# A change to a kernel

A Trainium2 kernel in Tile for eight cores. Each change is traced through the code before it is run; then its result is given, and at the end why.

## The inputs

From the reference program:

~~~python
D_MODEL = 1024
BATCH = 1
SEQ = 256
DEPTH = 1
D_MIX = D_MODEL
N_MIXERS = 4
GROUP_W = D_MIX // N_MIXERS
CONF_KERNEL = 31
CONF_GROUPS = 4
GN_EPS = 1e-5
SCONV_KERNEL = 3
ATT_HEADS = 4
HEAD_DIM = GROUP_W // ATT_HEADS
MOBA_BLOCK = 256
MOBA_TOP_K = 3
Q_BLOCK = 128
LRU_BLOCKS = 4
LRU_BLOCK_W = GROUP_W // LRU_BLOCKS
LRU_CONV = 4
LRU_C = 8.0
D_FF = 4 * D_MODEL
RMS_EPS = 1e-6
CONF_COLS = 2 * GROUP_W
SC_COLS = 3 * GROUP_W
ATT_COLS = 3 * GROUP_W
LRU_COLS = 2 * GROUP_W
IN_COLS = CONF_COLS + SC_COLS + ATT_COLS + LRU_COLS
kernel_name = "hybrid_parallel_groups_moba_rglru_conv"
_drawn_inputs = setup_float32
def setup_float32(seed: int = 0) -> dict:
    key = jax.random.key(0)
    ks = jax.random.split(key, 24)
    f32 = jnp.float32
    def nrm(k, shape, scale):
        return jax.random.normal(k, shape, f32) * scale
    def gain(k, shape):
        return 1.0 + 0.05 * jax.random.normal(k, shape, f32)
    u = jax.random.uniform(ks[20], (DEPTH, GROUP_W), f32, 0.9, 0.999)
    base = u ** (1.0 / LRU_C)
    lru_lam = jnp.log(base) - jnp.log1p(-base)
    return {
        "x": jax.random.normal(ks[0], (BATCH, SEQ, D_MODEL), f32),
        "pre_mix_g": gain(ks[1], (DEPTH, D_MODEL)),
        "w_in": nrm(ks[2], (DEPTH, D_MODEL, IN_COLS), D_MODEL ** -0.5),
        "conf_dw_w": nrm(ks[3], (DEPTH, CONF_KERNEL, GROUP_W), CONF_KERNEL ** -0.5),
        "conf_dw_b": nrm(ks[4], (DEPTH, GROUP_W), 0.02),
        "conf_gn_g": gain(ks[5], (DEPTH, GROUP_W)),
        "conf_gn_b": nrm(ks[6], (DEPTH, GROUP_W), 0.02),
        "sconv_w": nrm(ks[7], (DEPTH, SCONV_KERNEL, GROUP_W), SCONV_KERNEL ** -0.5),
        "lru_conv_w": nrm(ks[8], (DEPTH, LRU_CONV, GROUP_W), LRU_CONV ** -0.5),
        "lru_conv_b": nrm(ks[9], (DEPTH, GROUP_W), 0.02),
        "lru_wa": nrm(ks[10], (DEPTH, LRU_BLOCKS, LRU_BLOCK_W, LRU_BLOCK_W), LRU_BLOCK_W ** -0.5),
        "lru_ba": nrm(ks[11], (DEPTH, GROUP_W), 0.02),
        "lru_wx": nrm(ks[12], (DEPTH, LRU_BLOCKS, LRU_BLOCK_W, LRU_BLOCK_W), LRU_BLOCK_W ** -0.5),
        "lru_bx": nrm(ks[13], (DEPTH, GROUP_W), 0.02),
        "lru_lam": lru_lam,
        "w_out": nrm(ks[14], (DEPTH, D_MIX, D_MODEL), D_MIX ** -0.5),
        "post_mix_g": gain(ks[15], (DEPTH, D_MODEL)),
        "pre_mlp_g": gain(ks[16], (DEPTH, D_MODEL)),
        "mlp_w1": nrm(ks[17], (DEPTH, D_MODEL, D_FF), D_MODEL ** -0.5),
        "mlp_w2": nrm(ks[18], (DEPTH, D_FF, D_MODEL), D_FF ** -0.5),
        "post_mlp_g": gain(ks[19], (DEPTH, D_MODEL)),
    }
def setup_float32(seed=0):
    import zlib
    import numpy as np
    out = dict(_drawn_inputs(seed))
    spreads = {}
    factors = {'conf_dw_b': 3.614, 'conf_gn_b': 7.267, 'lru_ba': 59.076, 'lru_bx': 35.296}
    for name, (base, spread) in spreads.items():
        noise = np.random.default_rng([zlib.crc32(name.encode()), seed]).standard_normal(out[name].shape)
        drawn = base * np.exp(spread * noise) if base else spread * noise
        out[name] = __import__('jax').numpy.asarray(drawn.astype(out[name].dtype))
    for name, factor in factors.items():
        out[name] = (out[name] * factor).astype(out[name].dtype)
    return out
def setup_inputs():
    return {k: jnp.asarray(v).astype(jnp.bfloat16) for k, v in setup_float32(0).items()}
~~~

## The kernel

This version passes the check below. Lines that stand in the diff are not repeated here, as marked.

~~~python
import concourse.bass as bass
from concourse import mybir
from concourse.libnrt import ArmIdentity
E = mybir.EngineType
AF = mybir.ActivationFunctionType
OP = mybir.AluOpType
AX = mybir.AxisListType
BF = mybir.dt.bfloat16
F32 = mybir.dt.float32
GROUPS = [list(range(8))]
_RANK = [ArmIdentity(k, n=128).logical % 8 for k in range(128)]
ALIKE = [x for x in range(1, 128) if all(_RANK[k] == _RANK[k ^ x] for k in range(128))]
ARM_ENGINES = [E.PE, E.DVE, E.Activation, E.Pool, E.SP]
NEG = -1.0e30
def input_shard_spec():
    a8 = ("core_a", "core_b", "hbm")
    g4 = ("core_a", "core_b")
    vec = (None, g4)
    return {
        "w_in": (None, None, "hbm"),
        "conf_dw_w": (None, None, g4), "conf_dw_b": vec, "conf_gn_g": vec, "conf_gn_b": vec,
        "sconv_w": (None, None, g4), "lru_conv_w": (None, None, g4), "lru_conv_b": vec,
        "lru_wa": (None, g4, None, None), "lru_ba": vec, "lru_wx": (None, g4, None, None),
        "lru_bx": vec, "lru_lam": vec,
        "mlp_w1": (None, None, a8), "mlp_w2": (None, a8, None),
    }
def kernel(tc, ins, outs):
    nc = tc.nc
    V, S, P, T, SY = nc.vector, nc.scalar, nc.gpsimd, nc.tensor, nc.sync
    x = ins["x"][0]
    w_in = ins["w_in"][0]
    with tc.sbuf_pool(name="sb", bufs=1) as sb, tc.psum_pool(name="ps", bufs=1) as pp:
        def st(name, shape, dt=BF):
            return sb.tile(shape, dt, name=name)
        bank = [pp.tile([128, 512], F32, name=f"bank{i}") for i in range(8)]
        def pbf(i):
            return bank[i][:].bitcast(BF)
        xt = st("xt", [128, 2, 1024])
        wt = st("wt", [128, 8, 320])
        wo = st("wo", [128, 8, 1024])
        w1 = st("w1", [128, 8, 512])
# ... lines 42 to 73 stand in the diff
        ub = st("ub", [128, 256])
        uc = st("uc", [128, 256])
        zb = st("zb", [128, 288])
# ... lines 77 to 82 stand in the diff
        f3 = st("f3", [128, 128], F32)
        f4 = st("f4", [128, 128], F32)
        f5 = st("f5", [128, 128], F32)
        h0 = st("h0", [128, 128], F32)
        hc = st("hc", [128, 1], F32)
        tr = st("tr", [128, 128])
        ti = st("ti", [128, 128])
        xc = st("xc", [128, 128])
        gs = st("gs", [128, 128])
        g1 = st("g1", [128, 128])
# ... lines 93 to 100 stand in the diff
        ka = st("ka", [128, 256])
        pe_ = st("pexp", [128, 384])
        pt = st("ptT", [128, 384])
        vv = st("vv", [128, 2, 64])
        nm = st("nm", [128, 2], F32)
# ... lines 106 to 130 stand in the diff
            P.dma_start(out=gall[:, i, :], in_=ins[nme][0].rearrange("(j f) -> j f", j=4))
        wov = ins["w_out"][0].rearrange("(s m g c) d -> s m g c d", s=2, m=2, g=4)
        for g_ in range(4):
            for s_ in range(2):
                SY.dma_start(out=wo[0:64, 2 * g_ + s_, :], in_=wov[s_, 0, g_])
                SY.dma_start(out=wo[64:128, 2 * g_ + s_, :], in_=wov[s_, 1, g_])
        w1v = ins["mlp_w1"][0].rearrange("(k p) f -> p k f", p=128)
        w2v = ins["mlp_w2"][0].rearrange("(k p) f -> p k f", p=128)
        for k in range(0, 8, 2):
            SY.dma_start(out=w1[:, k:k + 2, :], in_=w1v[:, k:k + 2, :])
# ... lines 141 to 412 stand in the diff
            cc.wait_inc(s4_, inc, acquire=[oall[:]])
        out = outs[0][0].rearrange("(r t) (j f) -> j t r f", r=8, j=4)
        for j in range(4):
            (SY if j % 2 == 0 else S).dma_start(out=out[j], in_=oall[32 * j:32 * j + 32])
~~~

## The check

Each version is built for the chip and then run in the instruction-level simulator with its race detector on. The run must end, and the outputs must be finite and agree with the reference within bounds. A version can fail by a data race, a semaphore race, a deadlock, NaN or inf, wrong values, a read of memory that it has not written, or a refusal by the build. The simulator fills memory that was never written with NaN and refuses most reads of bytes that still belong to an earlier tile. Tile gives a tile its slot at its first write; tiles of one tag take their slots in the order in which the code first writes them, while other ready work may be reordered; a deadlock over slots is found when the kernel is built.

## Change 1, to the kernel above

~~~diff
--- before.py
+++ after.py
@@ -42,32 +42,38 @@
         w2 = st("w2", [128, 4, 1024])
         hT = st("hT", [128, 8, 256])
         sqj = st("sqj", [128, 1024])
+        sqk = st("sqk", [128, 1024])
         ident = st("ident", [128, 128])
-        ones = st("ones", [128, 128])
-        ones2 = st("ones2", [128, 256])
+        ones = st("ones", [128, 256])
         tri = st("tri", [128, 128])
         rows = st("rows", [8, 128])
         gcol = st("gcol", [128, 8], F32)
         ss = st("ss", [128, 2], F32)
-        lnv = st("lnv", [128, 2], F32)
+        mhalf = st("mhalf", [128, 2], F32)
+        ss2 = st("ss2", [128, 1], F32)
         rst = st("rst", [128, 2], F32)
         diag = st("diag", [128, 2, 128])
         rbc = st("rbc", [128, 256], F32)
         y = st("y", [128, 256])
         yr = st("yr", [128, 8, 32])
         xres = st("xres", [128, 256])
-        gpm = st("gpm", [128, 256])
-        gpl = st("gpl", [128, 256])
-        gpo = st("gpo", [128, 256])
-        bsel = st("bsel", [128, 128])
+        xg = st("xg", [128, 256])
+        gpm = st("gpm", [128, 256], F32)
+        gpl = st("gpl", [128, 256], F32)
+        gpo = st("gpo", [128, 256], F32)
+        gp2 = st("gp2", [128, 256], F32)
+        gall = st("gall", [4, 3, 256])
+        gsel = st("gsel", [4, 128])
+        msel = st("msel", [128, 32], F32)
+        bsel = st("bsel", [128, 128], F32)
         rsel = st("rsel", [128, 2, 32])
         epsn = st("epsn", [128, 1], F32)
-        epsg = st("epsg", [128, 1], F32)
         crow = st("crow", [64, 64])
+        lamc = st("lamc", [64, 1])
         ccol = st("ccol", [128, 64], F32)
-        ctap = st("ctap", [128, 32], F32)
+        ctap = st("ctap", [128, 32])
         cmat = st("cmat", [128, 64])
-        vmat = st("vmat", [128, 128])
+        hsel = st("hsel", [128, 2])
         lconv = st("lconv", [128, 16, 64])
         sdiag = st("sdiag", [128, 3, 64])
         ua = st("ua", [128, 256])
@@ -77,6 +83,8 @@
         th = st("th", [128, 256])
         sq = st("sq", [128, 128])
         bc = st("bc", [128, 4], F32)
+        gv = st("gv", [128, 2], F32)
+        gr = st("gr", [128, 2], F32)
         f0 = st("f0", [128, 128], F32)
         f1 = st("f1", [128, 128], F32)
         f2 = st("f2", [128, 128], F32)
@@ -93,8 +101,6 @@
         g2 = st("g2", [128, 128])
         g3 = st("g3", [128, 128])
         gg = st("gg", [128, 128])
-        gall = st("gall", [4, 3, 256])
-        gsel = st("gsel", [4, 128])
         wld = st("wld", [64, 2, 64])
         wab = st("wab", [128, 2, 128])
         qa = st("qa", [128, 256])
@@ -106,25 +112,34 @@
         sm = st("sm", [128, 2], F32)
         rsm = st("rsm", [128, 2], F32)
         sp = st("sp", [128, 4], F32)
+        dmy = st("dmy", [128, 2], F32)
+        def warm(n, w=256):
+            for _ in range(n):
+                T.matmul(bank[7][:, 0:w], lhsT=ones[:, 0:128], rhs=ones[:, 0:w], start=True, stop=True)
         V.memset(ones[:], 1.0)
-        V.memset(ones2[:], 1.0)
         V.memset(crow[:], 0.0)
+        V.memset(dmy[:], 1.0)
         SY.dma_start(out=xt[:, 0, :], in_=x[0:128, :])
-        S.dma_start(out=xt[:, 1, :], in_=x[128:256, :])
+        SY.dma_start(out=xt[:, 1, :], in_=x[128:256, :])
+        S.dma_start(out=lamc[:], in_=ins["lru_lam"][0].unsqueeze(1))
         S.dma_start(out=rows[:], in_=ins["pre_mix_g"][0].rearrange("(k p) -> k p", p=128))
         S.dma_start(out=crow[0:31, :], in_=ins["conf_dw_w"][0])
         S.dma_start(out=crow[40:44, :], in_=ins["lru_conv_w"][0])
+        S.activation(dmy[:, 0:1], dmy[:, 0:1], AF.Ln)
         pid = SY.partition_id()
-        wk = w_in.rearrange("(k p) (i f) -> p k i f", p=128, i=5)
+        wk = w_in.rearrange("(k p) f -> p k f", p=128)
         wtv = wt[:].rearrange("p k (i f) -> p k i f", i=5)
-        for i in range(5):
-            SY.dma_start(out=wtv[:, :, i], in_=wk[:, :, i, bass.ds((pid // 2) * 64, 64)])
-        P.affine_select(out=ident[:], in_=ones[:], pattern=[[-1, 128]], compare_op=OP.is_equal,
+        base = (pid // 2) * 64
+        first = base + (pid % 2) * 768
+        second = base + (1 - pid % 2) * 768
+        for i, off in enumerate((first, first + 256, second, second + 256, base + 512)):
+            SY.dma_start(out=wtv[:, :, i], in_=wk[:, :, bass.ds(off, 64)])
+        P.affine_select(out=ident[:], in_=ones[:, 0:128], pattern=[[-1, 128]], compare_op=OP.is_equal,
                         fill=0.0, base=0, channel_multiplier=1)
         P.dma_start(out=crow[36:39, :], in_=ins["sconv_w"][0])
         P.dma_start(out=wld[:, 0, :], in_=ins["lru_wa"][0, 0])
         P.dma_start(out=wld[:, 1, :], in_=ins["lru_wx"][0, 0])
-        for i, nme in ((47, "lru_lam"), (44, "lru_conv_b"), (45, "lru_ba"), (46, "lru_bx"), (32, "conf_dw_b"),
+        for i, nme in ((44, "lru_conv_b"), (45, "lru_ba"), (46, "lru_bx"), (32, "conf_dw_b"),
                        (33, "conf_gn_g"), (34, "conf_gn_b")):
             P.dma_start(out=crow[i:i + 1, :], in_=ins[nme][:, :])
         for i, nme in enumerate(["post_mix_g", "pre_mlp_g", "post_mlp_g"]):
@@ -141,272 +156,304 @@
         for k in range(4):
             SY.dma_start(out=w2[:, k, :], in_=w2v[:, k, :])
         V.memset(epsn[:], 1e-6)
-        V.memset(epsg[:], 1e-5)
-        for _ in range(14):
-            T.matmul(bank[7][:, 256:512], lhsT=ones[:], rhs=ones2[:], start=True, stop=True)
-        for aid in tc.SwitchCoreId(ARM_ENGINES, n=128, alike=ALIKE):
+        V.memset(mhalf[:], -0.5)
+        V.memset(zb[:], 0.0)
+        warm(13)
+        for aid in tc.SwitchCoreId([E.PE, E.DVE, E.Activation, E.Pool], n=128, alike=ALIKE):
             r = aid.logical % 8
             g, kind = r // 2, r % 2
-            co = g * 64
-            T.transpose(pbf(5)[:, 0:8], rows[:], ident[0:8, 0:8])
-            V.tensor_copy(gcol[:], pbf(5)[:, 0:8])
-            for hh in range(2):
-                T.transpose(pbf(6)[hh * 64:hh * 64 + 64, 0:64], crow[:], ident[0:64, 0:64])
-            V.tensor_copy(ccol[:], pbf(6)[:, 0:64])
             if kind == 0:
                 V.memset(cmat[:], -1.0 / 64)
                 V.tensor_tensor(cmat[0:64, :], cmat[0:64, :], ident[0:64, 0:64], op=OP.add)
                 V.tensor_tensor(cmat[64:128, :], cmat[64:128, :], ident[64:128, 64:128], op=OP.add)
-                V.memset(vmat[:], 0.0)
-                V.memset(vmat[0:64, 0:64], 1.0 / 64)
-                V.memset(vmat[64:128, 64:128], 1.0 / 64)
+                V.memset(hsel[:], 0.0)
+                V.memset(hsel[0:64, 0:1], 1.0 / 64)
+                V.memset(hsel[64:128, 1:2], 1.0 / 64)
                 V.memset(ctap[:], 0.0)
+                S.activation(dmy[:, 1:2], dmy[:, 1:2], AF.Tanh)
+            else:
+                lo_ = slice(0, 64)
+                V.tensor_scalar(sp[lo_, 0:1], lamc[:], -1.0, None, op0=OP.mult)
+                V.tensor_tensor(sp[lo_, 1:2], lamc[:], sp[lo_, 0:1], op=OP.min)
+                S.activation(sp[lo_, 2:3], sp[lo_, 1:2], AF.Exp)
+                S.activation(sp[lo_, 2:3], sp[lo_, 2:3], AF.Ln, bias=1.0)
+                V.tensor_scalar(sp[lo_, 0:1], sp[lo_, 0:1], 0.0, None, op0=OP.max)
+                V.tensor_tensor(sp[lo_, 3:4], sp[lo_, 2:3], sp[lo_, 0:1], op=OP.add)
+                for hh in range(2):
+                    q = slice(hh * 64, hh * 64 + 64)
+                    V.tensor_scalar(sp[q, 0:1], sp[lo_, 3:4], 4.0, None, op0=OP.mult)
+                    V.tensor_scalar(sp[q, 1:2], sp[lo_, 3:4], -4.0, None, op0=OP.mult)
+                P.memset(tri[:], 0.0)
+                P.affine_select(out=tri[:], in_=tri[:], pattern=[[-1, 128]], compare_op=OP.is_ge,
+                                fill=NEG, base=0, channel_multiplier=1)
+                P.memset(qa[64:65, :], 1.0)
+                P.iota(ka[64:65, :], pattern=[[1, 256]], base=0, channel_multiplier=0,
+                       allow_small_or_imprecise_dtypes=True)
+                P.tensor_scalar(ka[64:65, :], ka[64:65, :], 2.0 ** (-2.0 * (g + 1)), None, op0=OP.mult)
+                V.memset(wab[:], 0.0)
+            T.transpose(pbf(5)[:, 0:8], rows[:], ident[0:8, 0:8])
+            V.tensor_copy(gcol[:], pbf(5)[:, 0:8])
+            S.activation(sqj[:], xt[:, 0, :], AF.Square, accum_out=ss[:, 0:1])
+            V.scalar_tensor_tensor(sqk[:, 0:512], xt[:, 1, 0:512], 1.0, xt[:, 1, 0:512], op0=OP.mult, op1=OP.mult,
+                                   accum_out=ss[:, 1:2])
+            for t in range(2):
+                for k in range(8):
+                    b, o = k // 4, (k % 4) * 256
+                    T.transpose(pbf(b)[:, o + t * 128:o + t * 128 + 128], xt[:, t, k * 128:(k + 1) * 128], ident[:])
+            for k in range(8):
+                b, o = k // 4, (k % 4) * 256
+                if k % 2 == 0:
+                    V.tensor_scalar(hT[:, k, :], pbf(b)[:, o:o + 256], gcol[:, k:k + 1], None, op0=OP.mult)
+                else:
+                    S.activation(hT[:, k, :], pbf(b)[:, o:o + 256], AF.Copy, scale=gcol[:, k:k + 1])
+            S.activation(sqj[:, 0:512], xt[:, 1, 512:1024], AF.Square, accum_out=ss2[:])
+            for j in range(4):
+                T.matmul(bank[7][32 * j:32 * j + 32, 256:512], lhsT=ident[:, 32 * (r % 4):32 * (r % 4) + 32],
+                         rhs=xt[:, r // 4, 256 * j:256 * j + 256], start=True, stop=True, tile_position=(0, 32 * j))
+            for hh in range(2):
+                T.transpose(pbf(6)[hh * 64:hh * 64 + 64, 0:64], crow[:], ident[0:64, 0:64])
+            V.tensor_tensor(ss[:, 1:2], ss[:, 1:2], ss2[:], op=OP.add)
+            P.tensor_scalar(rst[:], ss[:], 1.0 / 1024, 1e-6, op0=OP.mult, op1=OP.add)
+            P.tensor_tensor(rst[:], rst[:], mhalf[:], op=OP.pow)
+            V.tensor_copy(ccol[:], pbf(6)[:, 0:64])
+            lo = 64 if kind == 0 else 0
+            psA, psB, ps3 = bank[2][:, 0:256], bank[3][:, 0:256], bank[4][64:128, 0:256]
+            for k in range(8):
+                T.matmul(psA, lhsT=wt[:, k, 0:128], rhs=hT[:, k, :], start=k == 0, stop=k == 7)
+            for t in range(2):
+                V.tensor_scalar(diag[:, t, :], ident[:], rst[:, t:t + 1], None, op0=OP.mult)
+                T.matmul(bank[5][:, t * 128:t * 128 + 128], lhsT=ones[:, 0:128], rhs=diag[:, t, :], start=True, stop=True)
+            V.tensor_copy(rbc[:], bank[5][:, 0:256])
+            for k in range(8):
+                T.matmul(psB, lhsT=wt[:, k, 128:256], rhs=hT[:, k, :], start=k == 0, stop=k == 7)
+            if kind == 0:
+                for k in range(8):
+                    T.matmul(ps3, lhsT=wt[:, k, 256:320], rhs=hT[:, k, :], start=k == 0, stop=k == 7)
+            else:
+                for t in range(2):
+                    for k in range(8):
+                        T.matmul(bank[4][:, t * 64:t * 64 + 64], lhsT=hT[:, k, t * 128:t * 128 + 128],
+                                 rhs=wt[:, k, 256:320], start=k == 0, stop=k == 7)
+            if kind == 0:
+                V.tensor_tensor(ua[:], psA, rbc[:], op=OP.mult)
                 V.tensor_scalar(ctap[0:64, 0:31], ccol[0:64, 0:31], 0.5, None, op0=OP.mult)
                 V.tensor_scalar(ctap[64:128, 0:30], ccol[64:128, 1:31], 0.5, None, op0=OP.mult)
-                for i in range(16):
-                    V.tensor_scalar(lconv[:, i, :], cmat[:], ctap[:, 2 * i:2 * i + 1], None, op0=OP.mult)
-                for i in range(3):
-                    V.tensor_scalar(sdiag[64:128, i, :], ident[64:128, 64:128], ccol[64:128, 36 + i:37 + i],
-                                    None, op0=OP.mult)
+                V.tensor_tensor(lconv[:], cmat[:].unsqueeze(1).to_broadcast([128, 16, 64]),
+                                ctap[:].rearrange("p (i two) -> p i two", two=2)[:, :, 0:1].to_broadcast([128, 16, 64]),
+                                op=OP.mult)
+                S.activation(th[0:64, :], ua[64:128, :], AF.Tanh, scale=0.5)
+                V.scalar_tensor_tensor(zb[0:64, 30:286], th[0:64, :], 1.0, ua[0:64, :], op0=OP.add, op1=OP.mult)
+                V.tensor_copy(zb[64:128, 29:285], zb[0:64, 30:286])
                 V.tensor_scalar(sq[0:64, 0:1], ccol[0:64, 32:33], 1.0, None, op0=OP.mult)
                 for hh in range(2):
                     T.matmul(bank[7][hh * 64:hh * 64 + 64, 0:1], lhsT=cmat[0:64, :], rhs=sq[0:64, 0:1],
                              start=True, stop=True)
                 V.tensor_copy(bc[:, 0:1], bank[7][:, 0:1])
                 V.tensor_scalar(bc[:, 1:3], ccol[:, 33:35], 0.5, None, op0=OP.mult)
-                V.memset(zb[:], 0.0)
-            else:
-                for i in range(2):
-                    V.tensor_scalar(lconv[0:64, i, :], ident[0:64, 0:64], ccol[0:64, 40 + 2 * i:41 + 2 * i], None, op0=OP.mult)
-                    V.tensor_scalar(lconv[64:128, i, :], ident[64:128, 64:128], ccol[64:128, 41 + 2 * i:42 + 2 * i], None,
-                                    op0=OP.mult)
-                V.tensor_scalar(sp[:, 0:1], ccol[:, 47:48], -1.0, None, op0=OP.mult)
-                V.tensor_tensor(sp[:, 1:2], ccol[:, 47:48], sp[:, 0:1], op=OP.min)
-                S.activation(sp[:, 2:3], sp[:, 1:2], AF.Exp)
-                S.activation(sp[:, 2:3], sp[:, 2:3], AF.Ln, bias=1.0)
-                V.tensor_scalar(sp[:, 0:1], sp[:, 0:1], 0.0, None, op0=OP.max)
-                V.tensor_tensor(sp[:, 2:3], sp[:, 2:3], sp[:, 0:1], op=OP.add)
-                V.tensor_scalar(sp[:, 0:1], sp[:, 2:3], 4.0, None, op0=OP.mult)
-                V.tensor_scalar(sp[:, 1:2], sp[:, 2:3], -4.0, None, op0=OP.mult)
-                V.tensor_scalar(bc[:, 0:2], ccol[:, 45:47], 0.5, None, op0=OP.mult)
-                V.memset(zb[:], 0.0)
-                V.memset(wab[:], 0.0)
-                for hh in range(2):
-                    q = slice(hh * 64, hh * 64 + 64)
-                    V.tensor_copy(wab[q, :, q], wld[:])
-                V.memset(tri[:], 0.0)
-                P.affine_select(out=tri[:], in_=tri[:], pattern=[[-1, 128]], compare_op=OP.is_ge,
-                                fill=NEG, base=0, channel_multiplier=1)
-                V.memset(qa[64:65, :], 1.0)
-                P.iota(ka[64:65, :], pattern=[[1, 256]], base=0, channel_multiplier=0,
-                       allow_small_or_imprecise_dtypes=True)
-                V.tensor_scalar(ka[64:65, :], ka[64:65, :], 2.0 ** (-2.0 * (g + 1)), None, op0=OP.mult)
-            for t in range(2):
-                S.activation(sqj[:], xt[:, t, :], AF.Square, accum_out=ss[:, t:t + 1])
-            for k in range(8):
-                b, o = k // 4, (k % 4) * 256
-                for t in range(2):
-                    T.transpose(pbf(b)[:, o + t * 128:o + t * 128 + 128], xt[:, t, k * 128:(k + 1) * 128], ident[:])
-                if k % 2 == 0:
-                    V.tensor_scalar(hT[:, k, :], pbf(b)[:, o:o + 256], gcol[:, k:k + 1], None, op0=OP.mult)
-                else:
-                    S.activation(hT[:, k, :], pbf(b)[:, o:o + 256], AF.Copy, scale=gcol[:, k:k + 1])
-            S.activation(lnv[:], ss[:], AF.Ln, scale=1.0 / 1024, bias=epsn[:])
-            S.activation(rst[:], lnv[:], AF.Exp, scale=-0.5)
-            for t in range(2):
-                V.tensor_scalar(diag[:, t, :], ident[:], rst[:, t:t + 1], None, op0=OP.mult)
-                T.matmul(bank[5][:, t * 128:t * 128 + 128], lhsT=ones[:], rhs=diag[:, t, :], start=True, stop=True)
-            V.tensor_copy(rbc[:], bank[5][:, 0:256])
-            for j in range(4):
-                T.matmul(bank[7][32 * j:32 * j + 32, 0:256], lhsT=ident[:, 32 * (r % 4):32 * (r % 4) + 32],
-                         rhs=xt[:, r // 4, 256 * j:256 * j + 256], start=True, stop=True, tile_position=(0, 32 * j))
-            S.copy(xres[:], bank[7][:, 0:256])
-            ps1, ps2 = bank[2][:, 0:256], bank[3][:, 0:256]
-            for k in range(8):
-                T.matmul(ps1, lhsT=wt[:, k, 0:128], rhs=hT[:, k, :], start=k == 0, stop=k == 7)
-            for k in range(8):
-                T.matmul(ps2, lhsT=wt[:, k, 192:320], rhs=hT[:, k, :], start=k == 0, stop=k == 7)
-            lo = 64 if kind == 0 else 0
-            ps3 = bank[4][lo:lo + 64, 0:256]
-            for k in range(8):
-                T.matmul(ps3, lhsT=wt[:, k, 128:192], rhs=hT[:, k, :], start=k == 0, stop=k == 7)
-            if kind == 0:
-                V.tensor_tensor(ua[:], ps1, rbc[:], op=OP.mult)
-                S.activation(th[0:64, :], ua[64:128, :], AF.Tanh, scale=0.5)
-                V.scalar_tensor_tensor(zb[0:64, 30:286], th[0:64, :], 1.0, ua[0:64, :], op0=OP.add, op1=OP.mult)
-                V.tensor_copy(zb[64:128, 29:285], zb[0:64, 30:286])
-                V.tensor_tensor(ub[64:128, :], ps2[0:64, :], rbc[0:64, :], op=OP.mult)
-                V.tensor_tensor(uc[64:128, :], ps2[64:128, :], rbc[64:128, :], op=OP.mult)
-                V.memset(qa[64:128, 0:2], 0.0)
-                V.tensor_tensor(th[64:128, :], ub[64:128, :], uc[64:128, :], op=OP.mult)
+                for i in range(3):
+                    V.tensor_scalar(sdiag[64:128, i, :], ident[64:128, 64:128], ccol[64:128, 36 + i:37 + i],
+                                    None, op0=OP.mult)
                 for i in range(16):
                     for hh in range(2):
                         T.matmul(bank[0][hh * 64:hh * 64 + 64, 0:128], lhsT=lconv[:, i, :],
                                  rhs=zb[:, 2 * i + 128 * hh:2 * i + 128 * hh + 128], start=i == 0, stop=i == 15)
                 psc = bank[0][:, 0:128]
+                V.tensor_tensor(ub[64:128, :], psB[0:64, :], rbc[0:64, :], op=OP.mult)
+                V.tensor_tensor(uc[64:128, :], psB[64:128, :], rbc[64:128, :], op=OP.mult)
+                V.tensor_tensor(th[64:128, :], ub[64:128, :], uc[64:128, :], op=OP.mult)
+                S.activation(sq[:], psc, AF.Square, bias=bc[:, 0:1])
+                T.matmul(bank[1][:, 0:2], lhsT=sq[:], rhs=hsel[:], start=True, stop=True)
+                V.tensor_scalar(gv[:], bank[1][:, 0:2], 1e-5, None, op0=OP.add)
+                P.tensor_tensor(gr[:], gv[:], mhalf[:], op=OP.pow)
                 pss = bank[6][64:128, 0:256]
                 T.matmul(pss, lhsT=sdiag[64:128, 2, :], rhs=th[64:128, :], start=True, stop=False)
                 T.matmul(bank[6][64:128, 1:256], lhsT=sdiag[64:128, 1, :], rhs=th[64:128, 0:255], start=False, stop=False)
                 T.matmul(bank[6][64:128, 2:256], lhsT=sdiag[64:128, 0, :], rhs=th[64:128, 0:254], start=False, stop=True)
+                for hh in range(2):
+                    V.tensor_scalar(diag[:, hh, :], ident[:], gr[:, hh:hh + 1], None, op0=OP.mult)
+                    T.matmul(bank[5][hh * 64:hh * 64 + 64, 0:128], lhsT=ones[:, 0:64], rhs=diag[:, hh, :],
+                             start=True, stop=True)
+                S.activation(f1[:], psc, AF.Identity, bias=bc[:, 0:1])
+                V.tensor_tensor(f2[:], f1[:], bank[5][:, 0:128], op=OP.mult)
+                S.activation(f3[:], f2[:], AF.Tanh, scale=bc[:, 1:2], bias=bc[:, 2:3])
+                V.tensor_scalar(f4[:], f2[:], bc[:, 1:2], bc[:, 2:3], op0=OP.mult, op1=OP.add)
                 V.tensor_tensor(ub[64:128, :], ps3, rbc[64:128, :], op=OP.mult)
                 V.tensor_tensor(y[64:128, :], pss, ub[64:128, :], op=OP.mult)
-                S.activation(sq[:], psc, AF.Square, bias=bc[:, 0:1])
-                T.matmul(bank[1][:, 0:128], lhsT=vmat[:], rhs=sq[:], start=True, stop=True)
-                S.activation(f0[:], bank[1][:, 0:128], AF.Ln, bias=epsg[:])
-                S.activation(f1[:], f0[:], AF.Exp, scale=-0.5)
-                V.scalar_tensor_tensor(f2[:], psc, bc[:, 0:1], f1[:], op0=OP.add, op1=OP.mult)
-                S.activation(f3[:], f2[:], AF.Tanh, scale=bc[:, 1:2], bias=bc[:, 2:3])
-                V.tensor_scalar(f4[:], f2[:], bc[:, 1:2], bc[:, 2:3], op0=OP.mult, op1=OP.add)
                 for hh in range(2):
                     q = slice(hh * 64, hh * 64 + 64)
                     V.scalar_tensor_tensor(y[0:64, hh * 128:hh * 128 + 128], f3[q, :], 1.0, f4[q, :],
                                            op0=OP.add, op1=OP.mult)
+                S.activation(dmy[:, 0:1], f3[:, 0:1], AF.Square)
+                S.activation(dmy[:, 0:1], dmy[:, 0:1], AF.Sqrt)
             else:
-                V.scalar_tensor_tensor(qa[0:64, :], ps1[0:64, :], 0.125, rbc[0:64, :], op0=OP.mult, op1=OP.mult)
-                V.tensor_tensor(ka[0:64, :], ps1[64:128, :], rbc[64:128, :], op=OP.mult)
-                V.tensor_tensor(zb[0:64, 3:259], ps2[0:64, :], rbc[0:64, :], op=OP.mult)
+                for i in range(2):
+                    V.tensor_scalar(lconv[0:64, i, :], ident[0:64, 0:64], ccol[0:64, 40 + 2 * i:41 + 2 * i],
+                                    None, op0=OP.mult)
+                    V.tensor_scalar(lconv[64:128, i, :], ident[64:128, 64:128], ccol[64:128, 41 + 2 * i:42 + 2 * i],
+                                    None, op0=OP.mult)
+                V.tensor_tensor(zb[0:64, 3:259], psA[0:64, :], rbc[0:64, :], op=OP.mult)
                 V.tensor_copy(zb[64:128, 2:258], zb[0:64, 3:259])
-                for hh in range(2):
-                    V.tensor_tensor(gs[hh * 64:hh * 64 + 64, :], ps2[64:128, hh * 128:hh * 128 + 128],
+                V.tensor_scalar(bc[:, 0:2], ccol[:, 45:47], 0.5, None, op0=OP.mult)
+                for hh in range(2):
+                    q = slice(hh * 64, hh * 64 + 64)
+                    V.tensor_copy(wab[q, :, q], wld[:])
+                for hh in range(2):
+                    for i in range(2):
+                        T.matmul(bank[6][hh * 64:hh * 64 + 64, 128:256], lhsT=lconv[:, i, :],
+                                 rhs=zb[:, 2 * i + 128 * hh:2 * i + 128 * hh + 128], start=i == 0, stop=i == 1)
+                S.activation(xc[:], bank[6][:, 128:256], AF.Identity, bias=ccol[:, 44:45])
+                for hh in range(2):
+                    V.tensor_tensor(gs[hh * 64:hh * 64 + 64, :], psA[64:128, hh * 128:hh * 128 + 128],
                                     rbc[64:128, hh * 128:hh * 128 + 128], op=OP.mult)
+                T.matmul(bank[7][:, 0:128], lhsT=wab[:, 0, :], rhs=xc[:], start=True, stop=True)
+                T.matmul(bank[5][:, 0:128], lhsT=wab[:, 1, :], rhs=xc[:], start=True, stop=True)
+                S.activation(tr[:], bank[7][:, 0:128], AF.Tanh, scale=0.5, bias=bc[:, 0:1])
+                S.activation(f0[:], tr[:], AF.Exp, scale=sp[:, 1:2], bias=sp[:, 1:2])
+                S.activation(f1[:], tr[:], AF.Tanh, scale=sp[:, 0:1], bias=sp[:, 0:1])
+                S.activation(ti[:], bank[5][:, 0:128], AF.Tanh, scale=0.5, bias=bc[:, 1:2])
+                V.scalar_tensor_tensor(qa[0:64, :], psB[0:64, :], 0.125, rbc[0:64, :], op0=OP.mult, op1=OP.mult)
+                V.tensor_tensor(ka[0:64, :], psB[64:128, :], rbc[64:128, :], op=OP.mult)
                 s0, s1 = bank[0][:, 0:128], bank[1][:, 0:256]
                 T.matmul(s0, lhsT=qa[0:65, 0:128], rhs=ka[0:65, 0:128], start=True, stop=False)
                 T.matmul(s0, lhsT=ident[:], rhs=tri[:], start=False, stop=True)
                 T.matmul(s1, lhsT=qa[0:65, 128:256], rhs=ka[0:65, :], start=True, stop=False)
                 T.matmul(bank[1][:, 128:256], lhsT=ident[:], rhs=tri[:], start=False, stop=True)
-                for hh in range(2):
-                    for i in range(2):
-                        T.matmul(bank[6][hh * 64:hh * 64 + 64, 0:128], lhsT=lconv[:, i, :],
-                                 rhs=zb[:, 2 * i + 128 * hh:2 * i + 128 * hh + 128], start=i == 0, stop=i == 1)
-                S.activation(xc[:], bank[6][:, 0:128], AF.Identity, bias=ccol[:, 44:45])
+                V.tensor_tensor(f2[:], f0[:], f0[:], op=OP.mult)
+                V.scalar_tensor_tensor(f3[:], f2[:], 1.0, f1[:], op0=OP.add, op1=OP.mult)
                 V.tensor_reduce(nm[:, 0:1], s0, axis=AX.X, op=OP.max, negate=True)
                 V.tensor_reduce(nm[:, 1:2], s1, axis=AX.X, op=OP.max, negate=True)
-                T.matmul(bank[7][:, 0:128], lhsT=wab[:, 0, :], rhs=xc[:], start=True, stop=True)
-                T.matmul(bank[5][:, 0:128], lhsT=wab[:, 1, :], rhs=xc[:], start=True, stop=True)
-                S.activation(tr[:], bank[7][:, 0:128], AF.Tanh, scale=0.5, bias=bc[:, 0:1])
-                S.activation(pe_[:, 0:128], s0, AF.Exp, bias=nm[:, 0:1], accum_out=sm[:, 0:1])
-                S.activation(pe_[:, 128:384], s1, AF.Exp, bias=nm[:, 1:2], accum_out=sm[:, 1:2])
-                S.activation(f0[:], tr[:], AF.Exp, scale=sp[:, 1:2], bias=sp[:, 1:2])
-                S.activation(f1[:], tr[:], AF.Tanh, scale=sp[:, 0:1], bias=sp[:, 0:1])
-                S.activation(ti[:], bank[5][:, 0:128], AF.Tanh, scale=0.5, bias=bc[:, 1:2])
                 P.tensor_tensor(g1[:], gs[:], gs[:], op=OP.mult)
                 P.tensor_scalar(g1[:], g1[:], 0.044715, 1.0, op0=OP.mult, op1=OP.add)
                 P.tensor_tensor(g2[:], g1[:], gs[:], op=OP.mult)
                 S.activation(g3[:], g2[:], AF.Tanh, scale=0.7978845608028654)
-                V.tensor_tensor(f2[:], f0[:], f0[:], op=OP.mult)
-                V.scalar_tensor_tensor(f3[:], f2[:], 1.0, f1[:], op0=OP.add, op1=OP.mult)
+                S.activation(pe_[:, 0:128], s0, AF.Exp, bias=nm[:, 0:1], accum_out=sm[:, 0:1])
+                S.activation(pe_[:, 128:384], s1, AF.Exp, bias=nm[:, 1:2], accum_out=sm[:, 1:2])
                 S.activation(f4[:], f3[:], AF.Sqrt, scale=0.25)
                 V.scalar_tensor_tensor(f5[:], ti[:], 1.0, xc[:], op0=OP.add, op1=OP.mult)
+                for t in range(2):
+                    V.tensor_scalar(vv[:, t, :], bank[4][:, t * 64:t * 64 + 64], rst[:, t:t + 1], None, op0=OP.mult)
                 V.reciprocal(rsm[:], sm[:])
                 V.tensor_scalar(pe_[:, 0:128], pe_[:, 0:128], rsm[:, 0:1], None, op0=OP.mult)
                 V.tensor_scalar(pe_[:, 128:384], pe_[:, 128:384], rsm[:, 1:2], None, op0=OP.mult)
-                V.tensor_tensor(ua[0:64, :], ps3, rbc[0:64, :], op=OP.mult)
-                for t in range(2):
-                    T.transpose(pbf(4)[:, 512 + t * 64:512 + t * 64 + 64], ua[0:64, t * 128:t * 128 + 128], ident[0:64, 0:64])
-                V.tensor_copy(vv[:].rearrange("p t d -> p (t d)"), pbf(4)[:, 512:640])
                 for t in range(3):
                     T.transpose(pbf(2)[:, t * 128:t * 128 + 128], pe_[:, t * 128:t * 128 + 128], ident[:])
                 V.tensor_copy(pt[:], pbf(2)[:, 0:384])
                 pso = bank[3][0:64, 0:256]
                 T.matmul(pso, lhsT=vv[:, 0, :], rhs=pt[:, 0:256], start=True, stop=False)
                 T.matmul(bank[3][0:64, 128:256], lhsT=vv[:, 1, :], rhs=pt[:, 256:384], start=False, stop=True)
-                V.tensor_copy(y[0:64, :], pso)
+                S.copy(y[0:64, :], pso)
+                V.scalar_tensor_tensor(gg[:], g3[:], 1.0, gs[:], op0=OP.add, op1=OP.mult)
                 V.tensor_tensor(f2[:], f4[:], f5[:], op=OP.mult)
                 V.tensor_tensor_scan(h0[0:64, :], f0[0:64, :], f2[0:64, :], 0.0, op0=OP.mult, op1=OP.add)
                 V.tensor_copy(hc[64:128, :], h0[0:64, 127:128])
                 V.tensor_tensor_scan(h0[64:128, :], f0[64:128, :], f2[64:128, :], hc[64:128, :], op0=OP.mult, op1=OP.add)
-                V.scalar_tensor_tensor(gg[:], g3[:], 1.0, gs[:], op0=OP.add, op1=OP.mult)
                 for hh in range(2):
                     q = slice(hh * 64, hh * 64 + 64)
                     V.scalar_tensor_tensor(y[64:128, hh * 128:hh * 128 + 128], h0[q, :], 0.5, gg[q, :],
                                            op0=OP.mult, op1=OP.mult)
-        for j in range(4):
-            V.tensor_copy(gsel[:, 32 * j:32 * j + 32], ident[0:4, j:j + 1].to_broadcast([4, 32]))
-        for i, dst in enumerate([gpm, gpl, gpo]):
-            T.matmul(bank[7][:, 0:256], lhsT=gsel[:], rhs=gall[:, i, :], start=True, stop=True)
-            S.copy(dst[:], bank[7][:, 0:256])
-        for a in range(4):
-            for b in range(4):
-                V.tensor_scalar(bsel[a * 32:a * 32 + 32, b * 32:b * 32 + 32], ident[a * 32:a * 32 + 32, a * 32:a * 32 + 32],
-                                1.0 / 1024, None, op0=OP.mult)
-        V.memset(rsel[:], 0.0)
-        for t in range(2):
-            with nc.allow_low_precision(reason="sums of a single one"):
-              V.tensor_reduce(rsel[:, t, 16 * t:16 * t + 16], ident[:].rearrange("p (a q) -> p q a", q=16),
-                            axis=AX.X, op=OP.add)
         with tc.collective(replica_groups=GROUPS, shared_outs=[yr[:]], sems=1) as cc:
             (s1_,) = cc.sems
             inc = cc.remote_dma_broadcast_einops(yr[:], y[:], remote_sem=s1_, rearrange="R p (S t) -> S p R t")
             cc.wait_inc(s1_, inc, acquire=[yr[:]])
+        S.copy(xres[:], bank[7][:, 256:512])
+        for j in range(4):
+            V.tensor_copy(gsel[:, 32 * j:32 * j + 32], ident[0:4, j:j + 1].to_broadcast([4, 32]))
+        for i, dst in enumerate([gpm, gpl, gpo]):
+            T.matmul(bank[1 + i][:, 0:256], lhsT=gsel[:], rhs=gall[:, i, :], start=True, stop=True)
+            S.copy(dst[:], bank[1 + i][:, 0:256])
+        P.tensor_tensor(gp2[:], gpm[:], gpl[:], op=OP.mult)
+        P.tensor_tensor(xg[:], xres[:], gpl[:], op=OP.mult)
+        V.tensor_reduce(msel[:], ident[:].rearrange("p (a q) -> p q a", q=32), axis=AX.X, op=OP.add)
+        V.tensor_scalar(bsel[:].rearrange("p (a q) -> p a q", q=32), msel[:].unsqueeze(1).to_broadcast([128, 4, 32]),
+                        1.0 / 1024, None, op0=OP.mult)
+        V.memset(rsel[:], 0.0)
+        with nc.allow_low_precision(reason="sums of a single one"):
+            for t in range(2):
+                V.tensor_reduce(rsel[:, t, 16 * t:16 * t + 16], ident[:].rearrange("p (a q) -> p q a", q=16),
+                                axis=AX.X, op=OP.add)
         psy = bank[0][:, 0:256]
+        warm(6)
         for k in range(8):
             for j in range(4):
                 T.matmul(bank[0][32 * j:32 * j + 32, 0:256], lhsT=yr[:, k, :], rhs=wo[:, k, 256 * j:256 * j + 256],
                          start=k == 0, stop=k == 7, tile_position=(0, 32 * j))
         n1 = st("n1", [128, 4], F32)
+        n2 = st("n2", [128, 4], F32)
         junk = st("junk", [128, 256])
+        junk2 = st("junk2", [128, 256])
         x2 = st("x2", [128, 256], F32)
-        t1 = st("t1", [128, 256], F32)
+        yg = st("yg", [128, 256], F32)
+        yg2 = st("yg2", [128, 256], F32)
         h2 = st("h2", [128, 256])
-        h2T = st("h2T", [128, 256])
-        ag = st("ag", [128, 8, 8, 32])
+        h2T = st("h2T", [128, 2, 128])
+        ag = [st(f"ag{c}", [128, 8, 128]) for c in range(2)]
+        rl = st("rl", [128, 4, 256])
         aT = st("aT", [128, 4, 256])
-        rl = st("rl", [128, 4, 256])
         part = st("part", [128, 2, 1024])
-        red = st("red", [128, 2, 1024])
+        red = [st(f"red{t}", [128, 1024]) for t in range(2)]
+        zg = st("zg", [128, 256], F32)
         ov = st("ov", [128, 256])
         oall = st("oall", [128, 8, 256])
-        ssb = st("ssb", [128, 4])
-        def rstd(src, i, b):
-            S.activation(junk[:], src, AF.Square, accum_out=n1[:, i:i + 1])
-            V.tensor_copy(ssb[:, i:i + 1], n1[:, i:i + 1])
-            T.matmul(bank[b][:, 0:1], lhsT=bsel[:], rhs=ssb[:, i:i + 1], start=True, stop=True)
-            S.activation(n1[:, i:i + 1], bank[b][:, 0:1], AF.Sqrt, bias=epsn[:])
-            V.reciprocal(n1[:, i:i + 1], n1[:, i:i + 1])
-            return n1[:, i:i + 1]
-        r1 = rstd(psy, 0, 1)
-        V.scalar_tensor_tensor(t1[:], psy, r1, gpm[:], op0=OP.mult, op1=OP.mult)
-        V.tensor_tensor(x2[:], t1[:], xres[:], op=OP.add)
-        r2 = rstd(x2[:], 1, 2)
-        V.scalar_tensor_tensor(h2[:], x2[:], r2, gpl[:], op0=OP.mult, op1=OP.mult)
+        S.activation(junk[:], psy, AF.Square, accum_out=n1[:, 0:1])
+        V.tensor_tensor(yg2[:], psy, gp2[:], op=OP.mult)
+        T.matmul(bank[1][:, 0:1], lhsT=bsel[:], rhs=n1[:, 0:1], start=True, stop=True)
+        S.activation(n2[:, 0:1], bank[1][:, 0:1], AF.Sqrt, bias=epsn[:])
+        V.reciprocal(n2[:, 0:1], n2[:, 0:1])
+        V.scalar_tensor_tensor(h2[:], yg2[:], n2[:, 0:1], xg[:], op0=OP.mult, op1=OP.add)
         for c in range(2):
-            T.transpose(pbf(3)[:, c * 128:c * 128 + 128], h2[:, c * 128:c * 128 + 128], ident[:])
-        V.tensor_copy(h2T[:], pbf(3)[:, 0:256])
-        with tc.collective(replica_groups=GROUPS, shared_outs=[ag[:]], sems=1) as cc:
-            (s2_,) = cc.sems
-            inc = cc.remote_dma_broadcast_einops(ag[:].rearrange("p r c t -> p r (c t)"), h2T[:], remote_sem=s2_,
-                                                 repeat="R p f -> S p R f")
-            cc.wait_inc(s2_, inc, acquire=[ag[:]])
-        for m in range(4):
-            pm = bank[4 + m][:, 0:256]
-            for k in range(8):
-                c, j = k % 2, k // 2
-                T.matmul(pm, lhsT=w1[:, k, m * 128:m * 128 + 128], rhs=ag[:, :, c * 4 + j, :].rearrange("p s (t q) -> p t s q", t=2), start=k == 0, stop=k == 7)
-            S.activation(rl[:, m, :], pm, AF.Relu)
-            V.tensor_tensor(aT[:, m, :], rl[:, m, :], rl[:, m, :], op=OP.mult)
+            T.transpose(pbf(3 - c)[:, 0:128], h2[:, c * 128:c * 128 + 128], ident[:])
+            if c == 0:
+                V.tensor_copy(h2T[:, c, :], pbf(3 - c)[:, 0:128])
+            else:
+                S.copy(h2T[:, c, :], pbf(3 - c)[:, 0:128])
+        with tc.collective(replica_groups=GROUPS, shared_outs=[ag[0][:], ag[1][:]], sems=2) as cc:
+            incs = [cc.remote_dma_broadcast_einops(ag[c][:], h2T[:, c, :], remote_sem=cc.sems[c],
+                                                   repeat="R p f -> S p R f") for c in range(2)]
+            for c in range(2):
+                cc.wait_inc(cc.sems[c], incs[c], acquire=[ag[c][:]])
+        V.tensor_tensor(yg[:], psy, gpm[:], op=OP.mult)
+        V.scalar_tensor_tensor(x2[:], yg[:], n2[:, 0:1], xres[:], op0=OP.mult, op1=OP.add)
+        S.activation(junk2[:], x2[:], AF.Square, accum_out=n1[:, 1:2])
+        T.matmul(bank[1][:, 1:2], lhsT=bsel[:], rhs=n1[:, 1:2], start=True, stop=True)
+        V.tensor_scalar(n2[:, 1:2], bank[1][:, 1:2], 1e-6, None, op0=OP.add)
+        V.scalar_tensor_tensor(n2[:, 2:3], n2[:, 1:2], 1e-6, n2[:, 1:2], op0=OP.mult, op1=OP.mult)
+        warm(18)
+        for c in range(2):
+            for m in range(4):
+                for j in range(4):
+                    T.matmul(bank[4 + m][:, 0:256] if m < 3 else bank[3][:, 0:256],
+                             lhsT=w1[:, 2 * j + c, m * 128:m * 128 + 128],
+                             rhs=ag[c][:].rearrange("p s (j t q) -> p j t s q", j=4, t=2)[:, j],
+                             start=c == 0 and j == 0, stop=c == 1 and j == 3)
+                if c == 1:
+                    pm = bank[4 + m][:, 0:256] if m < 3 else bank[3][:, 0:256]
+                    S.activation(rl[:, m, :], pm, AF.Relu)
+                    V.tensor_tensor(aT[:, m, :], rl[:, m, :], rl[:, m, :], op=OP.mult)
         for t in range(2):
-            for n in range(2):
-                pw = bank[2 * t + n][:]
-                for m in range(4):
-                    lh = aT[:, m, t * 128:t * 128 + 128]
-                    T.matmul(pw, lhsT=lh, rhs=w2[:, m, n * 512:n * 512 + 512], start=m == 0, stop=m == 3)
-                if n == 0:
-                    V.tensor_copy(part[:, t, n * 512:n * 512 + 512], pw)
-                else:
-                    S.copy(part[:, t, n * 512:n * 512 + 512], pw)
-        with tc.collective(replica_groups=GROUPS, shared_outs=[red[:]], sems=1) as cc:
-            (s3_,) = cc.sems
-            inc = cc.remote_dma_broadcast_einops(red[:], part[:], remote_sem=s3_,
-                                                 rearrange="R (S p) t c -> S (R p) t c")
-            cc.wait_inc(s3_, inc, acquire=[red[:]])
+            for m in range(4):
+                for n in range(2):
+                    T.matmul(bank[2 * t + n][:] if t == 0 else bank[4 + n][:], lhsT=aT[:, m, t * 128:t * 128 + 128],
+                             rhs=w2[:, m, n * 512:n * 512 + 512], start=m == 0, stop=m == 3)
+            bb = (bank[0], bank[1]) if t == 0 else (bank[4], bank[5])
+            V.tensor_copy(part[:, t, 0:512], bb[0][:])
+            S.copy(part[:, t, 512:1024], bb[1][:])
+        with tc.collective(replica_groups=GROUPS, shared_outs=[red[0][:], red[1][:]], sems=2) as cc:
+            incs = [cc.remote_dma_broadcast_einops(red[t][:], part[:, t, :], remote_sem=cc.sems[t],
+                                                   rearrange="R (S p) c -> S (R p) c") for t in range(2)]
+            for t in range(2):
+                cc.wait_inc(cc.sems[t], incs[t], acquire=[red[t][:]])
+        warm(8)
         for t in range(2):
             for j in range(4):
-                T.matmul(bank[4][32 * j:32 * j + 32, 0:256], lhsT=rsel[:, t, :], rhs=red[:, t, 256 * j:256 * j + 256],
+                T.matmul(bank[6][32 * j:32 * j + 32, 0:256], lhsT=rsel[:, t, :], rhs=red[t][:, 256 * j:256 * j + 256],
                          start=t == 0, stop=t == 1, tile_position=(0, 32 * j))
-        psz = bank[4][:, 0:256]
-        r3 = rstd(psz, 2, 5)
-        V.scalar_tensor_tensor(t1[:], psz, r3, gpo[:], op0=OP.mult, op1=OP.mult)
-        V.tensor_tensor(ov[:], t1[:], x2[:], op=OP.add)
+        psz = bank[6][:, 0:256]
+        S.activation(junk[:], psz, AF.Square, accum_out=n1[:, 2:3])
+        V.tensor_tensor(zg[:], psz, gpo[:], op=OP.mult)
+        T.matmul(bank[2][:, 0:1], lhsT=bsel[:], rhs=n1[:, 2:3], start=True, stop=True)
+        S.activation(n2[:, 3:4], bank[2][:, 0:1], AF.Sqrt, bias=n2[:, 2:3])
+        V.reciprocal(n2[:, 3:4], n2[:, 3:4])
+        V.scalar_tensor_tensor(ov[:], zg[:], n2[:, 3:4], x2[:], op0=OP.mult, op1=OP.add)
         with tc.collective(replica_groups=GROUPS, shared_outs=[oall[:]], sems=1) as cc:
             (s4_,) = cc.sems
             inc = cc.remote_dma_broadcast_einops(oall[:], ov[:], remote_sem=s4_, repeat="R p f -> S p R f")
~~~

### Trace

1. Hunks, in order.
   - Tiles: `ones` widens to 256; `ctap` becomes bf16; `gpm`, `gpl`, `gpo`, `bsel` become F32; `sqk`, `mhalf`, `ss2`, `xg`, `gp2`, `msel`, `lamc`, `hsel`, `gv`, `gr`, `dmy` are new; `ones2`, `lnv`, `epsg`, `vmat` go.
   - Loads: `lru_lam` goes to `lamc`; the five `wt` slots are filled in a core-dependent order.
   - Switch body: SP leaves the engine list; rstd uses `OP.pow` on Pool; banks 2 to 7 get new roles; v is projected token-major; the group norm goes through `hsel` and `diag`.
   - Tail: `xres` is copied from bank 7 columns 256:512; the pre-MLP norm leaves `h2`; the `ag` and `red` collectives are split with two semaphores each.

2. Do the `wt` slots match their readers? The local `w_in` has 2560/2 = 1280 columns. For `pid % 2` = 0 the slots hold blocks at 0, 256, 768, 1024, 512, so `psA` is conf, `psB` old blocks 3 and 4, `ps3` old block 2. The old `ps2` used `wt[:, k, 192:320]`, also blocks 3 and 4. For `pid % 2` = 1 they hold 768, 1024, 0, 256, 512: `psA` is LRU, `psB` q and k, the last v. The branch reads `psA[0:64]` into `zb`, `psA[64:128]` into `gs`, `psB` into `qa` and `ka`. The largest slice is 192 + 1024 + 64 = 1280, inside the row.

3. Is `lamc` right? `lru_lam[0]` is 64 long and `unsqueeze(1)` makes [64, 1]. Column 3 of `sp[0:64]` gets ln(1+exp(-|lam|)) + max(-lam, 0), and the `hh` loop writes columns 0 and 1 in both halves from it. Column 3 is not overwritten between trips. Row 47 of `crow` loses its load and also its only readers.

4. Sum of squares. `ss[:, 0:1]` comes from ScalarE over 1024 elements; `ss[:, 1:2]` from VectorE over 0:512, then `ss2` over 512:1024 is added. All outputs of accumulation are F32. Pool computes (ss/1024 + 1e-6) to the power `mhalf` = -0.5, reading SBUF only. The Trainium skill does not say whether Pool takes `pow`, nor whether `scalar_tensor_tensor` takes an accumulator; no printed rule refuses either.

5. Does the delayed `xres` read survive bank 7 traffic? Its matmuls fill columns 256:512. Later writers are column 0 (kind 0), columns 0:128 (kind 1), and `warm` at 0:256, all with `start=True`. The PSUM page of the Trainium skill says `first_mm` clears bits over the bank and not data, so the columns stay readable. `S.copy(xres[:], bank[7][:, 256:512])` then reads written data.

6. Kind 0 convolution. `ctap` values are bf16 inputs times 0.5, so bf16 is exact. The broadcast product takes column 2i; i = 0 gives taps 0 and 1, i = 7 gives 14 and 15, i = 15 gives tap 30 and the zero left by `V.memset(ctap[:], 0.0)`. The `zb` reads end at 30 + 128 + 128 = 286, inside 288, and the memset now precedes the switch.

7. Group norm. `lhsT=sq[:]`, `rhs=hsel[:]` give [128 times, 2] means, one per half. `gr` scales `ident` into `diag[:, hh, :]`, and `ones[:, 0:64]` spreads `gr[t, hh]` over partitions 64hh to 64hh+63 of bank 5. That matches the channel-by-half layout of `psc`. Reusing `diag` comes after the `rbc` matmuls. The bf16 `diag` adds rounding near 2^-9, as `rbc` already carried.

8. Kind 1 attention. v lands in `bank[4][:, t * 64:...]` as token by channel, and `rst[:, t:t+1]` is the matching per-token factor. The two t groups run one after the other, so the second `start` clears nothing still accumulating. `s0` and `s1` take banks 0 and 1 after the `hT` reads; `pt` reuses bank 2 after `zb` and `gs` read `psA`; `pso` reuses bank 3 after `qa` and `ka`. Tile orders these.

9. SP left the switch list: are SP instructions in its body? The body issues only on `T`, `V`, `S`, `P`. Two-input VectorE operations from SBUF keep equal start partitions, for example `f3[q, :]` with `f4[q, :]` and `h0[q, :]` with `gg[q, :]`.

10. `msel[p, q]` is one where p mod 32 = q, and broadcasting over four blocks gives the old `bsel`. Its matmul has F32 on both sides with `n1`, so no dtypes mix. `gsel` matmuls use banks 1, 2, 3, each copied to its F32 tile before later users in code order.

11. Is a norm missing from `h2`? It is psy·gpm·gpl·r1 + xres·gpl = x2·gpl, without r2. The MLP squares its relu, so its output is the true one divided by r2². With v = mean(x2²) + 1e-6 = 1/r2², the final norm needs 1e-6·v² as epsilon. `n2[:, 2:3]` is exactly v·1e-6·v and is the bias of the last Sqrt. The algebra is exact.

12. Split gather. `h2T[:, c, :]` holds feature 256j + 128c + p, which is row chunk 2j + c of `w1`. `rearrange("p s (j t q) -> p j t s q")[:, j]` gives 2·8·16 = 256 columns in the old order. Accumulators for m = 0, 1, 2, 3 sit in banks 4, 5, 6, 3; start is only at c = 0, j = 0, and stop at c = 1, j = 3. Nothing else starts a group there meanwhile: `warm` uses bank 7 and the x2 sum bank 1, and bank 3's transpose is read earlier.

13. Split reduction. t = 0 uses banks 0 and 1 after `yg` and `n2` have read them; t = 1 uses 4 and 5 after the Relu reads. `"R (S p) c -> S (R p) c"` yields 8·16 = 128 partitions, and `rsel[:, t, :]` sends p mod 16 to token 16t + q. Each transfer counts on its own `cc.sems[t]`, with its own `wait_inc` acquiring its own tile, so neither count can be met by the other's increments. The same holds for `ag`.

14. Remaining reads: every name removed has no reader left in the printed code; `dmy` is set before its first Ln; `sqk`, `junk` and `junk2` are only written. SBUF growth is a few KiB.

15. No fault follows from any step. The riskiest new access is the late `xres` read from bank 7, closed by `first_mm` clearing only bits and by disjoint columns; the dropped norm is closed by the `n2[:, 2:3]` bias. What stays open is whether the builder accepts Pool `pow` and the VectorE accumulator. The forecast is a pass.

Verdict before the run: it passes the check (chance of passing: 80 in 100).

### Result

The version passed the check.

## Why change 1 passed

A near version was refused by the build:

~~~text
AssertionError: scalar_tensor_tensor: in0 and in1 cannot both be in PSUM; an instruction reads at most one non-scalar input from PSUM (copy one to SBUF first)
~~~

From that version to this one:

~~~diff
--- before.py
+++ after.py
@@ -388,4 +388,5 @@
         h2T = st("h2T", [128, 2, 128])
         ag = [st(f"ag{c}", [128, 8, 128]) for c in range(2)]
+        rl = st("rl", [128, 4, 256])
         aT = st("aT", [128, 4, 256])
         part = st("part", [128, 2, 1024])
@@ -427,5 +428,6 @@
                 if c == 1:
                     pm = bank[4 + m][:, 0:256] if m < 3 else bank[3][:, 0:256]
-                    V.scalar_tensor_tensor(aT[:, m, :], pm, 0.0, pm, op0=OP.max, op1=OP.mult)
+                    S.activation(rl[:, m, :], pm, AF.Relu)
+                    V.tensor_tensor(aT[:, m, :], rl[:, m, :], rl[:, m, :], op=OP.mult)
         for t in range(2):
             for m in range(4):
~~~

The place that could most easily break is the squared ReLU on the MLP sums, which sit in PSUM: `pm = bank[4 + m][:, 0:256] if m < 3 else bank[3][:, 0:256]`. This version reads `pm` once, on ScalarE: `S.activation(rl[:, m, :], pm, AF.Relu)`. VectorE then takes both inputs from SBUF: `V.tensor_tensor(aT[:, m, :], rl[:, m, :], rl[:, m, :], op=OP.mult)`.

The near version wrote `V.scalar_tensor_tensor(aT[:, m, :], pm, 0.0, pm, op0=OP.max, op1=OP.mult)`. Both tensor inputs are `pm`, so both lie in PSUM, and the build stopped with "in0 and in1 cannot both be in PSUM". The message does not quote it, but it is the only line removed between the two versions and every line that stayed is accepted in this version's build, so the message means it.

The deciding rule is in the message: at most one non-scalar PSUM input per instruction. The Trainium skill's PSUM page agrees for VectorE and adds that trn2 reads the second input as zeros without an error. By that page the refused line would have made `aT` zero on a chip (not run).

The same rule holds in the group norm: `S.activation(f1[:], psc, AF.Identity, bias=bc[:, 0:1])` moves `psc` to SBUF before `V.tensor_tensor(f2[:], f1[:], bank[5][:, 0:128], op=OP.mult)`.

The trace in hindsight. The forecast was right. Steps 11 to 13 decided it: the dropped norm is repaid by `n2[:, 2:3]`, the split gather keeps 2·8·16 = 256 columns, and each split transfer has its own semaphore. The trace has a gap: no step counts PSUM inputs per VectorE instruction, and step 13 mentions "the Relu reads" without saying why ScalarE makes them. The pass settles the doubts left open in steps 4 and 15 for this build and simulator: `OP.pow` on Pool and `accum_out` on `V.scalar_tensor_tensor` are accepted. It does not settle them for a chip.

To carry over. When a change fuses or rewrites elementwise work on matmul results, count the tensor inputs of each VectorE instruction that lie in PSUM, counting one operand named twice as two; at most one is allowed.
